# A change to a kernel

A Trainium2 kernel in Tile for eight cores. Each change is traced through the code before it is run; then its result is given, and at the end why.

## The inputs

From the reference program:

~~~python
D_MODEL = 1024
BATCH = 1
SEQ = 2048
DEPTH = 1
CTX_LEN = 256
GRID_W = 64
HG_HEADS = 8
HG_HEAD_DIM = 128
HG_WIDTH = HG_HEADS * HG_HEAD_DIM
CONV_GROUPS = 8
CONV_WIDTH = 1024
CONV_K = 3
MIX_WIDTH = HG_WIDTH + CONV_WIDTH
HG_COLS = 5 * HG_WIDTH
CONV_COLS = 4 * CONV_WIDTH
IN_COLS = HG_COLS + CONV_COLS
CHUNK = 64
EPS = 1e-6
kernel_name = 'hymba_hgrn2_shortconv_prefix_dit'
_drawn_inputs = setup_float32
def setup_float32(seed: int = 0) -> dict:
    key = jax.random.key(0)
    ks = jax.random.split(key, 13)
    f32 = jnp.float32
    x = jax.random.normal(ks[0], (BATCH, SEQ, D_MODEL), f32)
    c = jax.random.normal(ks[1], (BATCH, D_MODEL), f32)
    ctx = jax.random.normal(ks[2], (BATCH, CTX_LEN, D_MODEL), f32)
    c_ctx = jax.random.normal(ks[3], (D_MODEL,), f32)
    norm_w = 1.0 + 0.02 * jax.random.normal(ks[4], (DEPTH, D_MODEL), f32)
    w_ada = 0.5 * D_MODEL ** -0.5 * jax.random.normal(ks[5], (DEPTH, D_MODEL, 3 * D_MODEL), f32)
    b_ada = 0.02 * jax.random.normal(ks[6], (DEPTH, 3 * D_MODEL), f32)
    w_in = D_MODEL ** -0.5 * jax.random.normal(ks[7], (DEPTH, D_MODEL, IN_COLS), f32)
    hg_lb_logits = 0.1 * jax.random.normal(ks[8], (2, DEPTH + 1, HG_WIDTH), f32)
    hg_onorm_w = 1.0 + 0.02 * jax.random.normal(ks[9], (DEPTH, HG_HEAD_DIM), f32)
    conv_w = CONV_K ** -0.5 * jax.random.normal(ks[10], (DEPTH, CONV_K, CONV_WIDTH), f32)
    w_out = MIX_WIDTH ** -0.5 * jax.random.normal(ks[11], (DEPTH, MIX_WIDTH, D_MODEL), f32)
    final_norm_w = 1.0 + 0.02 * jax.random.normal(ks[12], (D_MODEL,), f32)
    return {'x': x, 'c': c, 'ctx': ctx, 'c_ctx': c_ctx, 'norm_w': norm_w, 'w_ada': w_ada,
            'b_ada': b_ada, 'w_in': w_in, 'hg_lb_logits': hg_lb_logits, 'hg_onorm_w': hg_onorm_w,
            'conv_w': conv_w, 'w_out': w_out, 'final_norm_w': final_norm_w}
def setup_float32(seed=0):
    import zlib
    import numpy as np
    out = dict(_drawn_inputs(seed))
    spreads = {}
    factors = {'ctx': 64.0,
     'c_ctx': 64.0,
     'norm_w': 6.53,
     'b_ada': 2.905,
     'hg_lb_logits': 33.684,
     'hg_onorm_w': 64.0,
     'final_norm_w': 8.357}
    for name, (base, spread) in spreads.items():
        noise = np.random.default_rng([zlib.crc32(name.encode()), seed]).standard_normal(out[name].shape)
        drawn = base * np.exp(spread * noise) if base else spread * noise
        out[name] = __import__('jax').numpy.asarray(drawn.astype(out[name].dtype))
    for name, factor in factors.items():
        out[name] = (out[name] * factor).astype(out[name].dtype)
    return out
def setup_inputs():
    return {k: jnp.asarray(v).astype(jnp.bfloat16) for k, v in setup_float32(0).items()}
~~~

## The kernel

This version passes the check below. Parts that the changes do not touch are left out, as marked.

~~~python
from concourse import mybir
import concourse.bass as bass
from concourse.masks import make_identity
from concourse.libnrt import (
    PhysicalAddress,
    get_dma_mask_from_physical,
    logical_to_physical_core_id,
)
BF = mybir.dt.bfloat16
F32 = mybir.dt.float32
I32 = mybir.dt.int32
U16 = mybir.dt.uint16
A = mybir.AluOpType
AF = mybir.ActivationFunctionType
EPS = 1e-6
MESH = ("core_a", "core_b", "hbm")
GROUPS = [list(range(8))]
def input_shard_spec():
    return {
        "w_ada": (None, None, MESH),
        "b_ada": (None, MESH),
        "hg_lb_logits": (None, None, MESH),
        "conv_w": (None, None, MESH),
    }
def kernel(tc, ins, outs):
    nc = tc.nc
    out = outs[0]
    V, G, S, PE, SY = nc.vector, nc.gpsimd, nc.scalar, nc.tensor, nc.sync
    pid = SY.partition_id()
# ... lines 30 to 33 left out
    ):
        def bank(tag, name, dt=F32, n=512):
            return pp.tile([128, n], dt, name=name, tag=tag)
        S.preload_act_table_set("silu_and_others")
        crow = cst.tile([16, 128], BF, name="crow")
        brow = cst.tile([11, 128], BF, name="brow")
        rows = cst.tile([8, 128], BF, name="rows")
        xo = [cst.tile([128, 1024], BF, name=f"xo{h}", tag=f"xo{h}") for h in range(2)]
        xc = cst.tile([32, 1024], BF, name="xc", tag="xc")
        def load_x(h):
            for gg in range(2):
                SY.dma_start(out=xo[h][64 * gg:64 * gg + 64, :],
                             in_=ins["x"][0, bass.ds(pid * 64 + 512 * (2 * h + gg), 64), :])
        wada = cst.tile([128, 8, 384], BF, name="wada", tag="ycv0")
        wav = ins["w_ada"][0].rearrange("(k p) c -> p k c", p=128)
        S.dma_start(out=wada[:, 0:4], in_=wav[:, 0:4])
        load_x(0)
        SY.dma_start(out=wada[:, 4:8], in_=wav[:, 4:8])
        load_x(1)
        G.dma_start(out=crow[0:8, :], in_=ins["c"][0].rearrange("(k p) -> k p", p=128))
        G.dma_start(out=crow[8:16, :], in_=ins["c_ctx"][:].rearrange("(k p) -> k p", p=128))
        G.dma_start(out=brow[3:11, :], in_=ins["norm_w"][0].rearrange("(k p) -> k p", p=128))
        G.dma_start(out=brow[0:3, :], in_=ins["b_ada"][0].rearrange("(k p) -> k p", p=128))
        W = [cst.tile([128, 8, 128], BF, name=f"W{j}", tag=f"W{j}") for j in range(9)]
        wv = ins["w_in"][0].rearrange("(k p) (j c) -> p j k c", p=128, j=9)
        wo = [None] + [cst.tile([128, 4, 1024], BF, name=f"wo{q_}") for q_ in range(1, 4)]
        wos = cst.tile([128, 4, 4, 128], BF, name="wos", tag="ycv0")
        woc = ins["w_out"][0].rearrange("(q k p) c -> p q k c", p=128, k=4)
        def load_w(j, after=None, k0=0):
            if after is not None:
                V.tensor_copy(out=W[j][0:1, k0, 0:1], in_=after)
            return SY.dma_start(out=W[j][:, k0:], in_=wv[:, j, k0:, bass.ds(pid * 128, 128)])
        load_w(2)
        load_w(3)
        SY.dma_start(out=rows[0:4, :], in_=ins["hg_lb_logits"][:, :, :].rearrange("a b p -> (a b) p"))
        SY.dma_start(out=rows[4:7, :], in_=ins["conv_w"][0])
        SY.dma_start(out=rows[7:8, :], in_=ins["hg_onorm_w"][:, :])
        ident = cst.tile([128, 128], BF, name="ident")
        make_identity(nc, ident[:])
        ones = cst.tile([128, 128], BF, name="ones")
        V.memset(ones[:], 1.0)
        mhalf = cst.tile([128, 4], F32, name="mhalf")
        V.memset(mhalf[:], -0.5)
        eps1 = cst.tile([128, 1], F32, name="eps1")
        V.memset(eps1[:], EPS)
        ip = cst.tile([128, 32], I32, name="ip")
        it = cst.tile([128, 32], I32, name="it")
# ... lines 81 to 86 left out
        def keep_warm(n, rhs):
            for _ in range(n):
                PE.matmul(warm[:, 0:rhs.shape[-1]], lhsT=ones[:], rhs=rhs, start=True, stop=True)
        ssq = cst.tile([128, 3, 2], F32, name="ssq")
        rr = cst.tile([128, 3], F32, name="rr")
        junk = cst.tile([128, 1024], BF, name="junk", tag="X0")
        hs = [cst.tile([128, 8, 2, 64], BF, name=f"hs{h}", tag=f"hs{h}") for h in range(2)] + [cst.tile([128, 8, 32], BF, name="hs2")]
        hT = [cst.tile([128, 8, 512 if g < 4 else 256], BF, name=f"hT{g}", tag=f"hT{g}") for g in range(5)]
        ada = cst.tile([128, 8, 6], F32, name="ada")
        cols = cst.tile([128, 43], F32, name="cols")
        ada1 = cst.tile([128, 3, 2], F32, name="ada1")
        sc = cst.tile([128, 2, 8], BF, name="sc")
        xs = xo + [xc]
        def sumsq(h):
            n, x = (128, xo[h]) if h < 2 else (32, xc)
            w = 512 if h == 0 else 1024
            S.activation(out=junk[0:n, 0:w], in_=x[:, 0:w], func=AF.Square, scale=1.0 / 32, accum_out=ssq[0:n, h, 0:1])
            if h:
                return
            V.scalar_tensor_tensor(out=junk[0:n, 512:1024], in0=x[:, 512:1024], scalar=1.0 / 1024, in1=x[:, 512:1024],
                                   op0=A.mult, op1=A.mult, accum_out=ssq[0:n, h, 1:2])
        def rsq(h):
            n = 128 if h < 2 else 32
            sl = slice(h, h + 1)
            G.tensor_scalar(out=rr[0:n, sl], in0=ssq[0:n, h, 0:1], scalar1=ssq[0:n, h, 1:2] if h == 0 else 0.0,
                            scalar2=EPS, op0=A.add, op1=A.add)
            G.tensor_tensor(out=rr[0:n, sl], in0=rr[0:n, sl], in1=mhalf[0:n, 0:1], op=A.pow)
        def spread(h):
            n = 128 if h < 2 else 32
            dg = dgs[h] = wk.tile([128, 128], BF, name="dg", tag="dg", bufs=2)
            V.tensor_scalar(out=dg[0:n, 0:n], in0=ident[0:n, 0:n], scalar1=rr[0:n, h:h + 1], scalar2=None, op0=A.mult)
# ... lines 118 to 135 left out
        def share(g):
            src = hs[g // 2][:, :, g % 2, :] if g < 4 else hs[2][:]
            if g < 2:
                return [cc.remote_dma_broadcast_einops(hT[g][:, 4 * i:4 * i + 4], src[:, 4 * i:4 * i + 4],
                                                       remote_sem=cc.sems[(g, 9 + g)[i]], repeat="R p k t -> S p k (R t)")
                        for i in range(2)]
            return cc.remote_dma_broadcast_einops(hT[g][:], src, remote_sem=cc.sems[g], repeat="R p k t -> S p k (R t)")
        def arrive(g, inc):
            if g < 2:
                for i in range(2):
                    cc.wait_inc(cc.sems[(g, 9 + g)[i]], inc[i], acquire=[hT[g][:, 4 * i:4 * i + 4]])
            else:
                cc.wait_inc(cc.sems[g], inc, acquire=[hT[g][:]])
        def modulate(g):
            v = 0 if g < 4 else 1
            for k in range(8):
                x = hT[g][:, k]
                if g == 0 and k > 6:
                    S.activation(out=x, in_=x, func=AF.Identity, scale=gs[:, v, k:k + 1], bias=sh[:, v, k:k + 1])
                else:
                    (G if g == 4 else V).tensor_scalar(out=x, in0=x, scalar1=gs[:, v, k:k + 1], scalar2=sh[:, v, k:k + 1],
                                    op0=A.mult, op1=A.add)
        acc = tc.collective(replica_groups=GROUPS, shared_outs=[ada[:]] + [t[:] for t in hT + wo[1:]], sems=11)
        cc = acc.__enter__()
        pc0 = bank("tp", "pc0", BF, 1024)
        PE.transpose(pc0[:, 0:16], crow[:, :], ident[0:16, 0:16])
        sumsq(0)
        S.activation(out=sc[:].rearrange("p a k -> p (a k)"), in_=pc0[:, 0:16], func=AF.Silu)
# ... lines 164 to 169 left out
        pcb = bank("lv", "pcb", BF, 1024)
        PE.transpose(pcb[:, 0:11], brow[:, :], ident[0:11, 0:11])
        spread(0)
        V.tensor_copy(out=cols[:, 32:43], in_=pcb[:, 0:11])
        V.tensor_tensor(out=ada1[:], in0=pada[:, 0:6].rearrange("p (b v) -> p b v", b=3),
                        in1=cols[:, 32:35].unsqueeze(2).broadcast_to([128, 3, 2]), op=A.add)
        inc = cc.remote_dma_broadcast_einops(
            ada[:], ada1[:].rearrange("p b v -> p (b v)"), remote_sem=cc.sems[5], repeat="R p f -> S p R f")
        sumsq(1)
        rsq(1)
        normalise(0)
        i0 = share(0)
        V.tensor_copy(out=xc[0:1, 0:1], in_=hs[0][0:1, 7, 0, 0:1])
        SY.dma_start(out=xc[:], in_=ins["ctx"][0, bass.ds(pid * 32, 32), :])
        spread(1)
        normalise(1)
        cc.wait_inc(cc.sems[5], inc, acquire=[ada[:]])
        adav = ada[:].rearrange("p r (b v) -> p v (r b)", v=2)
        gs = cst.tile([128, 2, 8], F32, name="gs")
        sh = cst.tile([128, 2, 8], F32, name="sh")
        for v in range(2):
            V.scalar_tensor_tensor(out=gs[:, v, :], in0=adav[:, v, 8:16], scalar=1.0,
                                   in1=cols[:, 35:43], op0=A.add, op1=A.mult)
            V.tensor_copy(out=sh[:, v, :], in_=adav[:, v, 0:8])
        keep_warm(2, xo[0][:, 0:512])
        i1, i2 = share(1), share(2)
        arrive(0, i0)
        modulate(0)
        load_w(0, hs[1][0:1, 7, 0, 0:1])
        pcol = bank("lv", "pcol", BF, 1024)
        PE.transpose(pcol[:, 0:8], rows[:, :], ident[0:8, 0:8])
        V.tensor_copy(out=cols[:, 24:32], in_=pcol[:, 0:8])
        fa = cst.tile([128, 2], F32, name="fa")
        fb = cst.tile([128, 2], F32, name="fb")
        dl = cst.tile([128, 2], F32, name="dl")
        lg = cols[:, 24:28].rearrange("p (a b) -> p a b", b=2)
        V.tensor_tensor(out=dl[:], in0=lg[:, :, 0], in1=lg[:, :, 1], op=A.subtract)
        S.activation(out=dl[:], in_=dl[:], func=AF.Tanh, scale=0.5)
        V.tensor_scalar(out=fb[:], in0=dl[:], scalar1=-0.25, scalar2=0.25, op0=A.mult, op1=A.add)
        V.tensor_scalar(out=fa[:], in0=dl[:], scalar1=0.25, scalar2=0.75, op0=A.mult, op1=A.add)
        i3 = share(3)
        load_w(1, hT[0][0:1, 0, 0:1])
        arrive(1, i1)
        modulate(1)
        V.tensor_scalar(out=ip[:], in0=ip[:], scalar1=31, scalar2=None, op0=A.bitwise_and)
        V.tensor_tensor(out=ip[:], in0=ip[:], in1=it[:], op=A.bitwise_xor)
        masks = cst.tile([128, 5, 32], U16, name="masks")
# ... lines 217 to 219 left out
        for j in (4, 7, 5, 8, 6):
            wl = load_w(j, hT[1][0:1, 0, 0:1])
        V.tensor_copy(out=wos[0:1, 0, 0, 0:1], in_=hT[1][0:1, 0, 0:1])
        for q_ in range(4):
            SY.dma_start(out=wos[:, q_], in_=woc[:, q_, :, bass.ds(pid * 128, 128)])
        fnw = {n: cst.tile([128, 1024 // n], BF, name=f"fnw{n}") for n in (2, 4)}
        with tc.issue_after(wl.ins):
            for n in (2, 4):
                for c in range(n):
                    SY.dma_start(out=fnw[n][128 // n * c:128 // n * (c + 1), :],
                                 in_=ins["final_norm_w"][1024 // n * c:1024 // n * (c + 1)].unsqueeze(0).broadcast_to([128 // n, 1024 // n]))
        gcol = cst.tile([128, 1], F32, name="gcol")
        res = {}
        xr1 = cst.tile([128, 1024], BF, name="xr1", tag="xo1")
        xr = [xr1[:, 0:512], xr1[:, 512:1024], cst.tile([128, 512], BF, name="xr2", tag="hs0")]
        with tc.issue_after(wl.ins):
            for i, p in enumerate(((2, None), (3, None), (0, 0), (0, 1))):
                nt = 2 if p[1] is None else 4
                m, w = 128 // nt, 1024 // nt
                res[p] = xr[i][:, 0:w] if i < 2 else xr[2][:, 256 * (i - 2):256 * (i - 1)]
                for c in range(nt):
                    SY.dma_start(out=res[p][m * c:m * c + m, :],
                                 in_=ins["x"][0, bass.ds(pid * 64 + 512 * p[0] + m * (p[1] or 0), m), w * c:w * c + w])
        SY.dma_start(out=gcol[:], in_=ada[:].rearrange("p r f -> p (r f)")[:, bass.ds(pid * 2 + 32, 1)])
        NCH = (8, 8, 2)
        th, T, T16, K, Q, q, VT = [], [], [], [], [], [], []
        KA = cst.tile([128, 2, 2, 128, 8], BF, name="KA", tag="KA")
        QA = cst.tile([128, 2, 2, 128, 8], BF, name="QA", tag="QA")
        for h in range(3):
            n = NCH[h]
            T.append([cst.tile([128, 2, 128 >> l, n], F32, name=f"T{h}{l}", tag=f"T{n}_{l}", bufs=2 if l == 7 else 1) for l in range(8)])
            th.append([T[h][0][:, d] for d in range(2)])
            T16.append([cst.tile([128, 2, 128 >> l, n], BF, name=f"Tb{h}{l}", tag=f"Tb{n}_{l}") for l in range(7)])
            K.append(KA[:, h] if h < 2 else cst.tile([128, 2, 128, n], BF, name="K2"))
            VT.append(cst.tile([128, n, 128], BF, name=f"VT{h}"))
            if h < 2:
                Q.append(QA[:, h])
                q.append(cst.tile([128, 128, n], BF, name=f"q{h}", tag="q", bufs=2))
        def place(g):
            return (g // 2, 4 * (g % 2), 4) if g < 4 else (2, 0, 2)
        pend, ready, turn = [], [], [0]
        def block(name, steps, evac):
            turn[0] ^= 1
            tag = ("pj", "cj")[turn[0]]
            while sum(t == tag for t, _, _ in pend) > 1:
                flush(1)
            ps = bank(tag, name)
            for u in steps(ps):
                u()
                yield
            pend.append((tag, name, lambda: evac(ps)))
        def flush(n=None):
            for _ in range(len(pend) if n is None else n):
                _, name, ev = pend.pop(0)
                ev()
                ready.append(name)
        def cols_of(j, g):
            n = 512 if g < 4 else 256
            def steps(ps):
                return [lambda k=k: PE.matmul(ps[:, 0:n], lhsT=W[j][:, k, :], rhs=hT[g][:, k, :],
                                              start=(k == 0), stop=(k == 7)) for k in range(8)]
            return steps
        def zblock(g, d):
            h, c0, n = place(g)
            def evac(ps):
                f = th[h][d][:, :, c0:c0 + n]
                S.activation(out=f.rearrange("p t c -> p c t"),
                             in_=ps[:, 0:128 * n].rearrange("p (c t) -> p c t", t=128), func=AF.Tanh, scale=0.5)
                S.activation(out=f, in_=f, func=AF.Identity, scale=fb[:, d:d + 1], bias=fa[:, d:d + 1])
            return block(f"z{g}{d}", cols_of(2 + d, g), evac)
        def qblock(g):
            h, c0, n = place(g)
            def evac(ps):
                S.activation(out=q[h][:, :, c0:c0 + n].rearrange("p t c -> p c t"),
                             in_=ps[:].rearrange("p (c t) -> p c t", t=128), func=AF.Copy)
            return block(f"q{g}", cols_of(0, g), evac)
        def vblock(g):
            h, c0, n = place(g)
            def steps(ps):
                def unit(i, k0):
                    for k in range(k0, k0 + 4):
                        PE.matmul(ps[:, i * 128:(i + 1) * 128], lhsT=hT[g][:, k, 128 * i:128 * i + 128],
                                  rhs=W[1][:, k, :], start=(k == 0), stop=(k == 7))
                return [lambda i=i, k0=k0: unit(i, k0) for i in range(n) for k0 in (0, 4)]
            def evac(ps):
                S.activation(out=VT[h][:, c0:c0 + n, :].rearrange("p c v -> p (c v)"), in_=ps[:, 0:128 * n], func=AF.Copy)
            return block(f"v{g}", steps, evac)
        def kprep(h):
            for d in range(2):
                V.tensor_scalar(out=K[h][:, d], in0=th[h][d], scalar1=-1.0, scalar2=1.0, op0=A.mult, op1=A.add)
        def tree(h, eng=None):
            for l in range(7):
                src = T[h][l][:].rearrange("p d (b e) c -> p (d b) e c", e=2)
                G.tensor_tensor(out=T[h][l + 1][:].rearrange("p d b c -> p (d b) c"),
                                in0=src[:, :, 0, :], in1=src[:, :, 1, :], op=A.mult)
                if eng is not None and l < 6:
                    eng.tensor_copy(out=T16[h][l + 1][:], in_=T[h][l + 1][:])
        def cast(h, l):
            if l > 6:
                return
            S.activation(out=T16[h][l][:], in_=T[h][l][:], func=AF.Copy)
        def scale_blocks(h, l, arr, d, e):
            n, c = NCH[h], 1 << l
            x = arr[:, :, :, :].rearrange("p m (b e i) c -> p m b e i c", e=2, i=c)
            t = T16[h][l][:].rearrange("p d (b e) c -> p d b e c", e=2)
            dT, dA = d
            nb = 64 >> l
            a = x[:, dA, :, e]
            return V.tensor_tensor(out=a, in0=a,
                            in1=t[:, dT, :, 1 - e, :].unsqueeze(2).broadcast_to([128, nb, c, n]), op=A.mult)
        def update_k(h, l):
            scale_blocks(h, l, K[h], (0, 0), 0)
            scale_blocks(h, l, K[h], (1, 1), 1)
        def update_q(h, l):
            scale_blocks(h, l, Q[h], (0, 1), 1)
            scale_blocks(h, l, Q[h], (1, 0), 0)
        def interleaved(arr, l, j, ch):
            c = 1 << l
            full = arr[:]
            pstride = full.ap[0][0]
            off = full.offset + (32 * j) * 8 + ch
            return bass.AP(full.tensor, off, [[pstride, 128], [2 * c * 8, 16 // c], [128 * 8 + c * 8, 2], [8, c]])
        def merged(arr, l):
            c = 1 << l
            full = arr[:]
            x = cst.tile([128, 8, 128], BF, name="X", tag=f"X{l % 2}")
            S.activation(
                out=x[:].rearrange("p c (b e i) -> p c b e i", e=2, i=c), func=AF.Copy,
                in_=bass.AP(full.tensor, full.offset,
                            [[full.ap[0][0], 128], [1, 8], [2 * c * 8, 64 // c], [128 * 8 + c * 8, 2], [8, c]]))
            return x
        At = []
        def intra(h, nfs):
            At.append(cst.tile([128, 8, 128], BF, name=f"At{h}"))
            at = At[h]
            D = wk.tile([128, 8, 32], BF, name="D", tag="D", bufs=2)
            kd = cst.tile([128, 8, 128], BF, name="kd", tag="xc")
# ... lines 357 to 372 left out
            for l in range(5):
# ... lines 374 to 381 left out
                for ch in range(8):
                    for j in range(4):
                        PE.matmul(ps[32 * j:32 * j + 32, 32 * ch:32 * ch + 32], lhsT=x[:, ch, 32 * j:32 * j + 32],
                                  rhs=interleaved(Q[h], l, j, ch), start=True, stop=True, tile_position=(0, 32 * j))
                V.copy_predicated(out=D[:], mask=masks[:, l, :].unsqueeze(1).broadcast_to([128, 8, 32]),
                                  data=ps[:, 0:256].rearrange("p (c t) -> p c t", t=32))
                update_q(h, l)
# ... lines 389 to 396 left out
            for ch in range(8):
                for j in range(4):
                    b = slice(32 * j, 32 * j + 32)
                    o = slice(32 * (j ^ 1), 32 * (j ^ 1) + 32)
                    PE.matmul(ps[b, 32 * ch:32 * ch + 32], lhsT=x[:, ch, b], rhs=Q[h][:, (j & 1) ^ 1, o, ch],
                              start=True, stop=True, tile_position=(0, 32 * j))
            for j in range(4):
                b = slice(32 * j, 32 * j + 32)
# ... lines 405 to 413 left out
            for ch in range(8):
                for j in range(4):
# ... lines 416 to 418 left out
                    PE.matmul(ps[b, 64 * ch:64 * ch + 64], lhsT=x[:, ch, b], rhs=Q[h][:, 1 - e, o, ch],
                              start=True, stop=True, tile_position=(0, 32 * j))
            for e in range(2):
                b = slice(64 * e, 64 * e + 64)
# ... lines 423 to 427 left out
        KT = [cst.tile([128, 2, n, 128], BF, name=f"KT{h}", tag=f"KT{n}", bufs=1 if n == 2 else 2) for h, n in enumerate(NCH)]
        def ktrans(h):
            n = NCH[h]
            for d in range(2):
                ps = bank("tp", f"kt{h}{d}", BF, 1024)
                for ch in range(n):
                    PE.transpose(ps[:, ch * 128:(ch + 1) * 128], K[h][:, d, :, ch], ident[:])
                o = KT[h][:, d].rearrange("p c k -> p (c k)")
                if d == 0:
                    S.activation(out=o, in_=ps[:, 0:128 * n], func=AF.Copy)
                else:
                    V.tensor_copy(out=o, in_=ps[:, 0:128 * n])
        St = [[cst.tile([128, 8, 128], BF, name=f"St{d}{h}") for h in range(2)] for d in range(2)]
        sctx = cst.tile([128, 2, 128], BF, name="sctx")
        def state(d, c):
            return St[d][c // 8][:, c % 8, :]
        h_done = [False]
        def ubank(d, chunks):
            ps = bank(("tp", "lv" if h_done[0] else "tp")[d], f"u{d}c{chunks[0]}")
            for i, c in enumerate(chunks):
                if c == (15, 0)[d]:
                    continue
                h, ch = (2, c - 16) if c >= 16 else (c // 8, c % 8)
                PE.matmul(ps[:, 128 * i:128 * i + 128], lhsT=KT[h][:, d, ch, :], rhs=VT[h][:, ch, :], start=True, stop=True)
            return ps
        def decay(d, c):
            h, ch = (2, c - 16) if c >= 16 else (c // 8, c % 8)
            return T[h][7][:, d, 0, ch:ch + 1]
        def ctx_states():
            for d in range(2):
                order = ((16, 17), (17, 16))[d]
                ps = ubank(d, order)
                V.tensor_copy(out=sctx[:, d, :], in_=ps[:, 0:128])
                V.scalar_tensor_tensor(out=state(d, 0 if d == 0 else 15), in0=sctx[:, d, :], scalar=decay(d, order[1]),
                                       in1=ps[:, 128:256], op0=A.mult, op1=A.add)
        def chain(plan):
            banks = [ubank(d, ch) for d, ch in plan]
            for i in range(4):
                for (d, ch), ps in zip(plan, banks):
                    c = ch[i]
                    nx = c + 1 if d == 0 else c - 1
                    if 0 <= nx <= 15:
                        V.scalar_tensor_tensor(out=state(d, nx), in0=state(d, c), scalar=decay(d, c),
                                               in1=ps[:, 128 * i:128 * i + 128], op0=A.mult, op1=A.add)
        yhg = [cst.tile([128, 8, 64], BF, name=f"yhg{g}") for g in range(4)]
        ycv = [cst.tile([128, 8, 64], BF, name=f"ycv{g}", tag="ycv0" if g == 2 else f"ycv{g}") for g in range(4)]
        sg = [cst.tile([128, 512], BF, name=f"sg{g}", tag=f"sg{g}") for g in range(4)]
        def slot(y, g):
            return y[g][:]
        def byrank(a):
            return a.rearrange("p (r i) -> p r i", i=64)
        pos, rs = {}, {}
        rb = [wk.tile([128, 2, 4], BF, name=f"rb{h}") for h in range(2)]
        def outputs(g):
            h, c0 = g // 2, 4 * (g % 2)
            po = pos[g] = bank("lv", f"po{g}")
            for i in range(4):
                ch, c = c0 + i, 4 * g + i
                o = po[:, i * 128:(i + 1) * 128]
                PE.matmul(o, lhsT=VT[h][:, ch, :], rhs=At[h][:, ch, :], start=True, stop=False)
                PE.matmul(o, lhsT=state(0, c), rhs=Q[h][:, 1, :, ch], start=False, stop=False)
                PE.matmul(o, lhsT=state(1, c), rhs=Q[h][:, 0, :, ch], start=False, stop=True)
            sq = wk.tile([128, 512], BF, name="sq", tag="sq", bufs=2)
            S.activation(out=sq[:], in_=po[:], func=AF.Square)
            yield
            p2 = bank("tp", f"pss{g}")
            for i in range(4):
                PE.matmul(p2[:, i:i + 1], lhsT=sq[:, 128 * i:128 * i + 128], rhs=ones[:, 0:1], start=True, stop=True)
            r4 = wk.tile([128, 4], F32, name="r4", tag="r4", bufs=2)
            V.tensor_scalar(out=r4[:], in0=p2[:, 0:4], scalar1=1.0 / 128, scalar2=EPS, op0=A.mult, op1=A.add)
            G.tensor_tensor(out=rb[h][:, g % 2], in0=r4[:], in1=mhalf[:], op=A.pow)
            yield
        def spread_norms(h):
            dr = tc.dram_tile([128, 8], BF, name=f"dr{h}")
            rs[h] = wk.tile([128, 128, 2, 4], BF, name="rs", tag="rs", bufs=1)
            SY.dma_start(out=dr[:, :], in_=rb[h][:].rearrange("p g i -> p (g i)"))
            SY.dma_start(out=rs[h][:].rearrange("p t g i -> p (t g i)"),
                         in_=dr[:, :].flatten().unsqueeze(0).broadcast_to([128, 1024]))
        def normed(g):
            y1 = wk.tile([128, 512], BF, name="y1", tag="y1", bufs=1)
            V.scalar_tensor_tensor(out=y1[:].rearrange("p (i t) -> p i t", i=4), in0=pos[g][:].rearrange("p (i t) -> p i t", i=4),
                                   scalar=cols[:, 31:32], in1=rs[g // 2][:, :, g % 2, :].rearrange("p t i -> p i t"),
                                   op0=A.mult, op1=A.mult)
            V.tensor_tensor(out=slot(yhg, g), in0=byrank(y1[:]), in1=byrank(sg[g][:]), op=A.mult)
            send(0, g)
        up = [cst.tile([128, 8, 66], BF, name=f"up{i}") for i in range(2)]
        for u in up:
            V.memset(u[:, :, 0:1], 0.0)
            V.memset(u[:, :, 65:66], 0.0)
        def conv(g):
            cg = wk.tile([128, 512], BF, name="cg", tag="cg", bufs=2)
            sl = wk.tile([128, 512], BF, name="sl", tag="sl", bufs=2)
            u = up[g % 2]
            a = [wk.tile([128, 8, 64], BF, name=f"cva{t}", tag=f"cva{t}", bufs=1) for t in range(3)]
            def e_cg(ps):
                S.activation(out=cg[:], in_=ps[:], func=AF.Copy)
            def e_h(ps):
                V.tensor_tensor(out=u[:, :, 1:65], in0=ps[:].rearrange("p (r w) -> p r w", w=64),
                                in1=cg[:].rearrange("p (r w) -> p r w", w=64), op=A.mult)
                for t in range(2):
                    S.activation(out=a[t][:], in_=u[:, :, t:t + 64], func=AF.Copy, scale=cols[:, 28 + t:29 + t])
                V.tensor_scalar(out=a[2][:], in0=u[:, :, 2:66], scalar1=cols[:, 30:31], scalar2=None, op0=A.mult)
            def e_gate(ps):
                S.activation(out=sl[:], in_=ps[:], func=AF.Silu)
                V.tensor_tensor(out=a[0][:], in0=a[0][:], in1=a[1][:], op=A.add)
                V.tensor_tensor(out=a[0][:], in0=a[0][:], in1=a[2][:], op=A.add)
            def e_bg(ps):
                bv = wk.tile([128, 512], BF, name="bv", tag="bv", bufs=2)
                V.tensor_tensor(out=bv[:], in0=ps[:], in1=a[0][:].rearrange("p r w -> p (r w)"), op=A.mult)
                V.tensor_tensor(out=slot(ycv, g), in0=byrank(bv[:]), in1=byrank(sl[:]), op=A.mult)
                if g < 2 and not opened:
                    held.append(g)
                else:
                    send(1, g)
            for j, ev in ((7, e_cg), (5, e_h), (8, e_gate), (6, e_bg)):
                yield from block(f"c{j}g{g}", cols_of(j, g), ev)
        def gate(g):
            def evac(ps):
                S.activation(out=sg[g][:], in_=ps[:], func=AF.Silu)
            return block(f"g{g}", cols_of(4, g), evac)
        yart = [[cst.tile([128, 2, 8, 64], BF, name=f"yar{b}{h}", tag=f"W{2 * b + h}") for h in range(2)] for b in range(2)]
        yar = [[yart[b][g // 2][:, g % 2] for g in range(4)] for b in range(2)]
        incs = {}
        opened, held = [], []
        def link(b, g):
            if b == 1 and g < 2:
                return fcc, fcc.sems[4 + g]
            return ycc, ycc.sems[4 * b + g]
        def send(b, g):
            c, sem = link(b, g)
            incs[b, g] = c.remote_dma_broadcast_einops(yar[b][g][:], (yhg, ycv)[b][g][:], remote_sem=sem,
                                                       rearrange="R p S f -> S p R f")
        def recv(b, g):
            c, sem = link(b, g)
            c.wait_inc(sem, incs[b, g], acquire=[yar[b][g][:]])
        order = tc.manual_schedule(engines={mybir.EngineType.PE, mybir.EngineType.Activation,
                                            mybir.EngineType.Pool, mybir.EngineType.DVE})
# ... lines 565 to 592 left out
        def fill(n):
            return [next(stream, "end") for _ in range(n)][-1] != "end"
        def until(name):
            while name not in ready:
                if not any(nm == name for _, nm, _ in pend):
                    next(stream, None)
                else:
                    flush()
        pcs, s2s, sent, rooted = {}, {}, [], []
        def tiles(p):
            return 2 if p[1] is None else 4
        def opart(p, b):
            g, sub = p
            nt = tiles(p)
            m, w = 128 // nt, 1024 // nt
            lo = 0 if sub is None else 32 * sub
            h, gg = g // 2, g % 2
            first = p not in pcs
            if first:
                pcs[p] = bank(("cj", "pj")[gg] if h else "lv", f"pc{g}{sub}")
            def mm(lhsT, rhs, start, stop):
                for c in range(nt):
                    PE.matmul(pcs[p][m * c:m * c + m, 0:w], lhsT=lhsT, rhs=rhs(slice(w * c, w * c + w)),
                              start=start, stop=stop, tile_position=(0, m * c))
            direct = p in res
            if first and not direct:
                mm(ident[:, 64 * gg + lo:64 * gg + lo + m], lambda cs: xo[h][:, cs], True, False)
                yield
            for r in range(8):
                mm(yar[b][g][:, r, lo:lo + m], lambda cs: wo[2 * b + r // 4][:, r % 4, cs], first and direct and r == 0, r == 7 and not first)
                yield
        def square(p):
            w = 1024 // tiles(p)
            s2 = s2s[p] = wk.tile([128, 2], F32, name="s2", tag="s2", bufs=2)
            if p in res:
                y = cst.tile([128, 512], F32, name="y", tag=("hs1", "W4")[len(sent) % 2])
                V.tensor_tensor(out=y[:, 0:w], in0=pcs[p][:, 0:w], in1=res[p], op=A.add)
                pcs[p] = y
            S.activation(out=junk2[:, 0:w], in_=pcs[p][:, 0:w], func=AF.Square, accum_out=s2[:, 0:1])
            if p == (1, 1):
                yw = s2s[p, "w"] = cst.tile([128, 256], BF, name="yw", tag="hs1")
                V.tensor_tensor(out=yw[:, 0:w], in0=pcs[p][:, 0:w], in1=fnw[tiles(p)][:], op=A.mult)
        def final(p):
            return fin[p[0]][:] if p[1] is None else fin[p[0]][:, p[1]]
        def stats(p):
            w, s2 = 1024 // tiles(p), s2s[p]
            pq = bank("tp", f"pq{p[0]}{p[1]}")
            PE.matmul(pq[:, 0:1], lhsT=fold[tiles(p)], rhs=s2[:, 0:1], start=True, stop=True)
            if rooted:
                S.activation(out=s2[:, 1:2], in_=pq[:, 0:1], func=AF.Sqrt, scale=1.0 / 1024, bias=eps1[:])
                V.reciprocal(out=s2[:, 1:2], in_=s2[:, 1:2])
            else:
                V.tensor_scalar(out=s2[:, 1:2], in0=pq[:, 0:1], scalar1=1.0 / 1024, scalar2=EPS, op0=A.mult, op1=A.add)
                G.tensor_tensor(out=s2[:, 1:2], in0=s2[:, 1:2], in1=mhalf[:, 0:1], op=A.pow)
        def scale(p):
            w, s2 = 1024 // tiles(p), s2s[p]
            if (p, "w") in s2s:
                V.tensor_scalar(out=final(p)[:, 0, :], in0=s2s[p, "w"][:, 0:w], scalar1=s2[:, 1:2], scalar2=None, op0=A.mult)
                return
            V.scalar_tensor_tensor(out=final(p)[:, 0, :], in0=pcs[p][:, 0:w], scalar=s2[:, 1:2], in1=fnw[tiles(p)][:],
                                   op0=A.mult, op1=A.mult)
        def finish(p):
            stats(p)
            scale(p)
        def collect(p):
            g, sub = p
            nt = tiles(p)
            m = 128 // nt
            r_ = fcc.sems[(2, 3, 0, 1)[g] if not sub else 6 + g]
            for arm in tc.SwitchCoreId([mybir.EngineType.Pool], n=128):
                r = arm.logical % 8
                base = arm.logical - r
                t = logical_to_physical_core_id(base)
                pa = PhysicalAddress.from_phys(t)
                mask = get_dma_mask_from_physical(int(arm) % 128, t)
                if r:
                    fcc.remote_dma(final(p)[:, r, :], final(p)[:, 0, :], remote_sem=r_, pid=pa.pnc, routing_id=pa.rid,
                                   dma_engine_mask=mask)
                else:
                    tot = sum(bin(get_dma_mask_from_physical(logical_to_physical_core_id(base + s), t)).count("1")
                              for s in range(1, 8))
                    fcc.wait_inc(r_, tot, acquire=[final(p)])
                    if p == (1, 1):
                        for c in range(2, nt):
                            store(G, p, c)
            sent.append(p)
        def store(eng, p, c):
            nt, w = tiles(p), 1024 // tiles(p)
            o = out[0, 512 * p[0]:512 * p[0] + 512, w * c:w * c + w].rearrange("(r s i) j -> s i r j", s=nt // 2, r=8)[p[1] or 0]
            eng.dma_start(out=o, in_=final(p)[128 // nt * c:128 // nt * (c + 1), :, :])
        def drive(it, n=None):
            k = 0
            while (n is None or k < n) and next(it, "end") != "end":
                k += 1
        until("z10")
        sumsq(2)
        rsq(2)
        arrive(2, i2)
        modulate(2)
        until("z11")
        cast(0, 0)
        kprep(0)
# ... lines 695 to 703 left out
        until("q1")
        started = False
        for l in intra(0, (8, 8, 8, 8, 10, 10, 12)):
            if not started and l >= 4 and "z31" in ready:
                started = True
                kprep(1)
                G.tensor_copy(out=T16[1][0][:], in_=T[1][0][:])
# ... lines 711 to 713 left out
        wo[0] = cst.tile([128, 4, 1024], BF, name="wo0", tag="T8_0")
        dgf = wk.tile([128, 128], BF, name="dgf")
        gbc = cst.tile([128, 128], BF, name="gbc")
        for l in intra(1, (8,) * 7):
# ... lines 718 to 723 left out
            if l == 1:
                V.tensor_scalar(out=dgf[:], in0=ident[:], scalar1=gcol[:, 0:1], scalar2=None, op0=A.mult)
                for k in range(2):
                    update_k(2, k)
            if l == 2:
                pg = bank("tp", "pg")
                PE.matmul(pg[:, 0:128], lhsT=ones[:], rhs=dgf[:], start=True, stop=True)
                S.activation(out=gbc[:], in_=pg[:, 0:128], func=AF.Copy)
                for k in range(2, 5):
                    update_k(2, k)
            if l == 3:
                for k in range(5, 7):
                    update_k(2, k)
                V.tensor_tensor(out=wos[:].rearrange("p q k c -> p (q k) c"), in0=wos[:].rearrange("p q k c -> p (q k) c"),
                                in1=gbc[:].unsqueeze(1).broadcast_to([128, 16, 128]), op=A.mult)
                iw = [cc.remote_dma_broadcast_einops(wo[q_][:], wos[:, q_], remote_sem=cc.sems[5 + q_],
                                                     repeat="R p k c -> S p k (R c)") for q_ in (1, 2, 3)]
                for q_ in (1, 2, 3):
                    cc.wait_inc(cc.sems[5 + q_], iw[q_ - 1], acquire=[wo[q_][:]])
            if l == 4:
                ktrans(2)
# ... lines 745 to 752 left out
        acc.__exit__(None, None, None)
        ybl = tc.collective(replica_groups=GROUPS, shared_outs=[yart[0][0][:], yart[0][1][:], yart[1][1][:], wo[0][:]], sems=9)
        ycc = ybl.__enter__()
        iw0 = ycc.remote_dma_broadcast_einops(wo[0][:], wos[:, 0], remote_sem=ycc.sems[8], repeat="R p k c -> S p k (R c)")
        ktrans(1)
        fill(8)
        flush()
        chain([(0, (4, 5, 6, 7))])
        fill(4)
        h_done[0] = True
        chain([(1, (15, 14, 13, 12)), (0, (8, 9, 10, 11))])
        flush()
# ... lines 765 to 768 left out
        fill(4)
        h_done[0] = False
        def rest():
            for c in ((7, 6, 5, 4), (3, 2, 1, 0)):
                chain([(1, c)])
                yield
        def run(gens, nf):
            gens = list(gens)
            while gens:
                for it in list(gens):
                    if next(it, "end") == "end":
                        gens.remove(it)
                        continue
                    flush()
                    fill(nf)
# ... lines 784 to 793 left out
        spread_norms(0)
        ycc.wait_inc(ycc.sems[8], iw0, acquire=[wo[0][:]])
        foldt = cst.tile([128, 2, 128], F32, name="fold", tag="X0")
        fold = {2: foldt[:, 0], 4: foldt[:, 1]}
        junk2 = cst.tile([128, 512], BF, name="junk2", tag="X1")
        for c in range(2):
            V.tensor_copy(out=fold[2][:, 64 * c:64 * c + 64], in_=ident[:, 0:64])
            V.tensor_tensor(out=fold[2][:, 64 * c:64 * c + 64], in0=fold[2][:, 64 * c:64 * c + 64], in1=ident[:, 64:128], op=A.add)
        for c in range(4):
            V.tensor_tensor(out=fold[4][:, 32 * c:32 * c + 32], in0=fold[2][:, 0:32], in1=fold[2][:, 32:64], op=A.add)
# ... lines 804 to 810 left out
        normed(1)
        square((2, None))
        flush()
        recv(0, 3)
        recv(1, 3)
        drive(opart((3, None), 0))
        it = opart((3, None), 1)
        drive(it, 2)
        stats((2, None))
        for b, g in ((0, 0), (0, 1)):
            recv(b, g)
        ybl.__exit__(None, None, None)
        fin = [cst.tile([128, 2, 8, 256] if g < 2 else [128, 8, 512], BF, name=f"fin{g}", tag=("KA", "QA", "hT2", "hT3")[g])
               for g in range(4)]
        with tc.collective(replica_groups=GROUPS, shared_outs=[yart[1][0][:]] + [t[:] for t in fin], sems=8) as fcc:
            opened.append(1)
            for g in held:
                send(1, g)
            scale((2, None))
            collect((2, None))
            drive(it)
            square((3, None))
            until("c6g1")
            finish((3, None))
            collect((3, None))
            S.preload_act_table_set("sqrt_and_others")
            rooted.append(1)
            recv(1, 0)
            last = None
            for p in ((0, 0), (0, 1), (1, 0), (1, 1)):
                if p == (1, 0):
                    recv(1, 1)
                for b in (0, 1):
                    it = opart(p, b)
                    if b == (last in res) and last is not None:
                        drive(it, 5 if b else 8)
                        finish(last)
                        collect(last)
                        last = None
                    drive(it)
                square(p)
                last = p
            finish(last)
            collect(last)
            with tc.If(pid == 0):
                for p in sent:
                    for c in range(2 if p == (1, 1) else tiles(p)):
                        store(SY, p, c)
        order.__exit__(None, None, None)
~~~

## The check

Each version is built for the chip and then run in the instruction-level simulator with its race detector on. The run must end, and the outputs must be finite and agree with the reference within bounds. A version can fail by a data race, a semaphore race, a deadlock, NaN or inf, wrong values, a read of memory that it has not written, or a refusal by the build. The simulator fills memory that was never written with NaN and refuses most reads of bytes that still belong to an earlier tile. Tile gives a tile its slot at its first write; tiles of one tag take their slots in the order in which the code first writes them, while other ready work may be reordered; a deadlock over slots is found when the kernel is built. The race detector takes semaphore waits and drains, with what follows from them, as order. Queue order serves between TensorE's matmuls and transposes, except in the row-tile case below; on another engine it does not order a compute instruction's write after an earlier compute instruction's read, whatever the distance. It also counts as data races, when nothing orders them, two engines on one PSUM bank and 32-partition quadrant, reads included; two matmuls from different row tiles of one tiling mode into one bank and quadrant; and two Pool instructions in which different Q7 cores both read or both write the same 16 partitions, the cores being counted from each operand's start partition. A wait on an engine's compute instruction covers its earlier compute instructions. Most reads of SBUF or PSUM bytes last written under another tensor's name are refused, padding included.

## Change 1, to the kernel above

~~~diff
--- before.py
+++ after.py
@@ -632,8 +632,11 @@
             if p == (1, 1):
                 yw = s2s[p, "w"] = cst.tile([128, 256], BF, name="yw", tag="hs1")
                 V.tensor_tensor(out=yw[:, 0:w], in0=pcs[p][:, 0:w], in1=fnw[tiles(p)][:], op=A.mult)
-        def final(p):
-            return fin[p[0]][:] if p[1] is None else fin[p[0]][:, p[1]]
+        def land(p, r):
+            g, sub = p
+            if g == 1:
+                return fq[sub][:] if r == 0 else fd[sub][r, :, :].rearrange("i (c j) -> c i j", c=4)
+            return fin[g][:, r, :] if sub is None else fin[g][:, sub, r, :]
         def stats(p):
             w, s2 = 1024 // tiles(p), s2s[p]
             pq = bank("tp", f"pq{p[0]}{p[1]}")
@@ -647,9 +650,9 @@
         def scale(p):
             w, s2 = 1024 // tiles(p), s2s[p]
             if (p, "w") in s2s:
-                V.tensor_scalar(out=final(p)[:, 0, :], in0=s2s[p, "w"][:, 0:w], scalar1=s2[:, 1:2], scalar2=None, op0=A.mult)
+                V.tensor_scalar(out=land(p, 0), in0=s2s[p, "w"][:, 0:w], scalar1=s2[:, 1:2], scalar2=None, op0=A.mult)
                 return
-            V.scalar_tensor_tensor(out=final(p)[:, 0, :], in0=pcs[p][:, 0:w], scalar=s2[:, 1:2], in1=fnw[tiles(p)][:],
+            V.scalar_tensor_tensor(out=land(p, 0), in0=pcs[p][:, 0:w], scalar=s2[:, 1:2], in1=fnw[tiles(p)][:],
                                    op0=A.mult, op1=A.mult)
         def finish(p):
             stats(p)
@@ -666,20 +669,32 @@
                 pa = PhysicalAddress.from_phys(t)
                 mask = get_dma_mask_from_physical(int(arm) % 128, t)
                 if r:
-                    fcc.remote_dma(final(p)[:, r, :], final(p)[:, 0, :], remote_sem=r_, pid=pa.pnc, routing_id=pa.rid,
-                                   dma_engine_mask=mask)
+                    src = land(p, 0)
+                    if g == 1:
+                        pass
+                    fcc.remote_dma(land(p, r), src, remote_sem=fcc.sems[8 + sub] if g == 1 and r > 3 else r_,
+                                   pid=pa.pnc, routing_id=pa.rid, dma_engine_mask=mask)
                 else:
-                    tot = sum(bin(get_dma_mask_from_physical(logical_to_physical_core_id(base + s), t)).count("1")
-                              for s in range(1, 8))
-                    fcc.wait_inc(r_, tot, acquire=[final(p)])
-                    if p == (1, 1):
-                        for c in range(2, nt):
-                            store(G, p, c)
+                    adds = [bin(get_dma_mask_from_physical(logical_to_physical_core_id(base + s), t)).count("1")
+                            for s in range(1, 8)]
+                    if g == 1:
+                        fcc.wait_inc(r_, sum(adds[:3]), acquire=[fd[sub][0:4]])
+                        fcc.wait_inc(fcc.sems[8 + sub], sum(adds[3:]), acquire=[fd[sub][4:8]])
+                    else:
+                        fcc.wait_inc(r_, sum(adds), acquire=[fin[g][:] if sub is None else fin[g][:, sub]])
             sent.append(p)
-        def store(eng, p, c):
+        def store(p):
+            g, sub = p
             nt, w = tiles(p), 1024 // tiles(p)
-            o = out[0, 512 * p[0]:512 * p[0] + 512, w * c:w * c + w].rearrange("(r s i) j -> s i r j", s=nt // 2, r=8)[p[1] or 0]
-            eng.dma_start(out=o, in_=final(p)[128 // nt * c:128 // nt * (c + 1), :, :])
+            if g == 1:
+                o = out[0, 512:1024, :].rearrange("(r s i) j -> s r i j", s=2, r=8)[sub]
+                SY.dma_start(out=o[0].rearrange("i (c j) -> c i j", c=4), in_=fq[sub][:])
+                SY.dma_start(out=o[1:4], in_=fd[sub][1:4])
+                SY.dma_start(out=o[4:8], in_=fd[sub][4:8])
+                return
+            for c in range(nt):
+                o = out[0, 512 * g:512 * g + 512, w * c:w * c + w].rearrange("(r s i) j -> s i r j", s=nt // 2, r=8)[sub or 0]
+                SY.dma_start(out=o, in_=(fin[g][:] if sub is None else fin[g][:, sub])[128 // nt * c:128 // nt * (c + 1), :, :])
         def drive(it, n=None):
             k = 0
             while (n is None or k < n) and next(it, "end") != "end":
@@ -820,9 +835,11 @@
         for b, g in ((0, 0), (0, 1)):
             recv(b, g)
         ybl.__exit__(None, None, None)
-        fin = [cst.tile([128, 2, 8, 256] if g < 2 else [128, 8, 512], BF, name=f"fin{g}", tag=("KA", "QA", "hT2", "hT3")[g])
-               for g in range(4)]
-        with tc.collective(replica_groups=GROUPS, shared_outs=[yart[1][0][:]] + [t[:] for t in fin], sems=8) as fcc:
+        fin = {g: cst.tile([128, 2, 8, 256] if g == 0 else [128, 8, 512], BF, name=f"fin{g}", tag=t)
+               for g, t in ((0, "KA"), (2, "hT2"), (3, "hT3"))}
+        fq = [cst.tile([128, 256], BF, name=f"fq{i}", tag=("Tb8_1", "T8_2")[i]) for i in range(2)]
+        fd = [tc.dram_tile([8, 32, 1024], BF, name=f"fd{i}") for i in range(2)]
+        with tc.collective(replica_groups=GROUPS, shared_outs=[yart[1][0][:]] + [t[:] for t in fin.values()] + [t[1:8] for t in fd], sems=10) as fcc:
             opened.append(1)
             for g in held:
                 send(1, g)
@@ -831,10 +848,10 @@
             drive(it)
             square((3, None))
             until("c6g1")
+            S.preload_act_table_set("sqrt_and_others")
+            rooted.append(1)
             finish((3, None))
             collect((3, None))
-            S.preload_act_table_set("sqrt_and_others")
-            rooted.append(1)
             recv(1, 0)
             last = None
             for p in ((0, 0), (0, 1), (1, 0), (1, 1)):
@@ -854,6 +871,5 @@
             collect(last)
             with tc.If(pid == 0):
                 for p in sent:
-                    for c in range(2 if p == (1, 1) else tiles(p)):
-                        store(SY, p, c)
+                    store(p)
         order.__exit__(None, None, None)
~~~

### Trace

1. The hunks in order.
   - `final(p)` becomes `land(p, r)`. For g = 1, row 0 is the SBUF tile `fq[sub]` and rows 1 to 7 are rows of the DRAM tile `fd[sub]`. Other groups keep `fin`.
   - `scale` writes `land(p, 0)`.
   - `collect` sends with `land(p, r)` as destination. For g = 1 and r > 3 it uses `fcc.sems[8 + sub]`, and core 0 waits twice.
   - `store(p)` covers a whole part, always on SY. For g = 1 it issues three DMAs. The Pool stores of (1, 1) go away.
   - `fin` loses entry 1 (tag QA). `fq` takes tags `Tb8_1` and `T8_2`, `fd` is [8, 32, 1024] BF in DRAM, and sems go from 8 to 10.
   - The sqrt preload and `rooted.append(1)` move ahead of `finish((3, None))`.
   - The closing loop calls `store(p)` once per part.

2. Does `land` keep the old addresses for g other than 1? (2, None) at r = 0 gives `fin[2][:, 0, :]`, a [128, 512] slice, as w = 512 requires. (0, 1) at r = 5 gives `fin[0][:, 1, 5, :]`, a [128, 256] slice. Both equal the old `final(p)[:, r, :]`, so these parts keep their destinations.

3. Are the semaphore indices free? The parts use 0 for (2, None), 1 for (3, None), 2 for (0, 0), 3 for (1, 0), 6 for (0, 1) and 7 for (1, 1). `link(1, g)` uses 4 and 5 for g < 2. The new ones are 8 and 9, and `sems=10` holds 0 to 9. No semaphore has two uses.

4. Do the counts match? `adds[s - 1]` belongs to sender s. `sum(adds[:3])` takes s = 1, 2, 3, and `sum(adds[3:])` takes s = 4 to 7. The sender at r = 3 fails `r > 3` and signals `r_`; the sender at r = 4 signals `sems[8 + sub]`. Sender 7 is in the second sum. Each target counts every increment of its own senders, so neither wait can be met early or left short by this division.

5. Who writes `fq` before it is read? For (1, 0), `scale` runs `V.scalar_tensor_tensor(out=land(p, 0), in0=pcs[p][:, 0:w], ...)` with w = 256, filling all [128, 256] of `fq[0]`. For (1, 1), `V.tensor_scalar` fills `fq[1]` from `yw`. One PSUM input is used in the first case and none in the second. Both outputs are SBUF. `finish(last)` precedes `collect(last)`, so the send on Pool and the store on SY follow by tracked dependence.

6. Do the borrowed slots fit, and are they free? `Tb8_1` held `T16[h][1]`, [128, 2, 64, 8] BF, 2048 bytes per partition. `T8_2` held [128, 2, 32, 8] F32, also 2048 bytes. `fq` needs 512. The printed readers of those tiles are `tree`, `cast` and `scale_blocks`, which run inside or before the two `intra` loops, while `fq` is first written after (0, 1). No printed line writes those tags in between. `fq` is only a source of remote DMAs, so no peer writes its slot, and it needs no entry in `shared_outs` (as with `ada1` and `hs`). Lines 804 to 810 are left out and are not guessed at.

7. Is the DRAM addressing right? `fd[sub][r]` is [32, 1024], and `"i (c j) -> c i j"` with c = 4 gives [4, 32, 256]. The source is [128, 256]. `opart` puts column block c on partitions 32c to 32c + 31, so partition 32c + i holds row i, columns 256c on. Flattened, source order is (c, i, j), equal to the destination order, with 32768 elements each. The output view `"(r s i) j -> s r i j"` with s = 2, r = 8 has i = 32, and `[sub]` selects rows 64r + 32·sub + i, the same rows as the old store. `o[1:4]` and `fd[sub][1:4]` are both [3, 32, 1024]; the second slice is [4, 32, 1024]. The values land in their places.

8. Is the rank difference between [4, 32, 256] and [128, 256] fatal? It occurs in the send and in the first store, and `if g == 1: pass` leaves `src` unchanged. The Trainium skill's DMA page says an SBUF-side pattern must not step whole partitions in a non-leading dim. Here the SBUF side keeps its 128 partitions in dim 0 and the split is on the DRAM side, the form that page recommends. Whether the builder demands equal shapes rather than equal counts is not shown. This stays a residual risk of H.

9. May a remote DMA end in HBM? The Trainium skill's page on hangs counts "a remote DMA into HBM" among remote writes, so the destination kind exists. No crossbar transpose is issued nearby in the printed lines. `tc.dram_tile` is already used for `dr`, where a write is followed by a read under tracking.

10. What orders the reads of `fd`? The waits acquire `fd[sub][0:4]` and `fd[sub][4:8]`. SY reads `[1:4]` and `[4:8]`, both inside the acquired ranges, on core 0 only. Row 0 of `fd` is never written and never read. The first acquire reaches row 0 while `shared_outs` lists `t[1:8]`. No printed line requires an acquire to lie inside the shared range, but a check of that kind would be another route to H. Different senders write different rows, so those writes do not overlap.

11. Does the removal of Pool's stores lose an order? They read `final(p)` after the Pool wait on the same arm. SY now follows that wait through the acquire. Output rows and column blocks of the parts are disjoint: for (2, None) c covers 0 and 1, for (0, ·) 0 to 3, and g = 1 writes full rows once. Nothing is stored twice or omitted.

12. Does the earlier preload break an activation? Between the old and new place stand only `finish` and `collect` of (3, None). `stats` now takes the `rooted` branch: `S.activation(... AF.Sqrt, scale=1.0 / 1024, bias=eps1[:])`, then `V.reciprocal`. It computes the same 1/sqrt(mean + eps) as the pow. `eps1` is set at the start and `fold[2]` exists. `until("c6g1")` has already emptied the last printed Silu conv blocks. `s2[:, 1:2]` is written by ScalarE and read by VectorE, a dependence Tile carries with a semaphore.

13. Could the order deadlock? Core 0's Pool waits twice per g = 1 part, after all cores reach `collect` in the same sequence. Senders 1 to 7 wait for nothing from that part. SY stores follow `sent`, those of `fin` and `fd` each after its own acquire. No cycle appears.

14. Weighing: the counts, indices, rows and slots agree, and every read has a writer ordered before it. The riskiest new access is the remote write of `fq` into `fd[sub][r]` and its readback, closed by the two `fcc.wait_inc` calls whose acquires cover rows 1 to 7. What remains is a builder refusal over the unequal ranks or the row-0 acquire, which the printed lines do not establish. The forecast is a pass.

Verdict before the run: it passes the check (chance of passing: 64 in 100).

### Result

The version passed the check.

## Why change 1 passed

A near version read memory that it had not written, or went out of bounds:

~~~text
concourse.bass_interp.WorkerFailure: Worker process crashed during simulation: 1 (exit code 1)
Worker 1 raised ValueError: fq0_2084: access pattern [[32768, 4], [256, 128], [1, 256]] at element offset 0, with 2-byte elements, spans bytes [0, 65536) of each partition, counted from the tensor's first byte there, but the tensor's bytes there are [0, 2048). On trn2 a run past the end does not wrap into the next partition: it lands on whatever is allocated after the tensor in the same one. Keep the access inside the tensor, or allocate one tensor that covers the whole range
~~~

From that version to this one (the hunks that bear on the fault; 7 others are left out):

~~~diff
--- before.py
+++ after.py
@@ -643,5 +636,5 @@
             g, sub = p
             if g == 1:
-                return fq[sub, r // 4][:, r % 4, :]
+                return fq[sub][:] if r == 0 else fd[sub][r, :, :].rearrange("i (c j) -> c i j", c=4)
             return fin[g][:, r, :] if sub is None else fin[g][:, sub, r, :]
         def stats(p):
@@ -692,8 +688,8 @@
             nt, w = tiles(p), 1024 // tiles(p)
             if g == 1:
-                for q_ in range(2):
-                    t0 = 512 + 256 * sub + 128 * q_
-                    SY.dma_start(out=out[0, t0:t0 + 128, :].rearrange("(i r) (c j) -> c i r j", r=4, c=4),
-                                 in_=fq[sub, q_][:].rearrange("(c i) r j -> c i r j", c=4))
+                o = out[0, 512:1024, :].rearrange("(r s i) j -> s r i j", s=2, r=8)[sub]
+                SY.dma_start(out=o[0].rearrange("i (c j) -> c i j", c=4), in_=fq[sub][:])
+                SY.dma_start(out=o[1:4], in_=fd[sub][1:4])
+                SY.dma_start(out=o[4:8], in_=fd[sub][4:8])
                 return
             for c in range(nt):
@@ -842,6 +838,7 @@
         fin = {g: cst.tile([128, 2, 8, 256] if g == 0 else [128, 8, 512], BF, name=f"fin{g}", tag=t)
                for g, t in ((0, "KA"), (2, "hT2"), (3, "hT3"))}
-        fq = {(i // 2, i % 2): cst.tile([128, 4, 256], BF, name=f"fq{i}", tag=("T8_1", "Tb8_0", "Tb8_1", "T8_2")[i]) for i in range(4)}
-        with tc.collective(replica_groups=GROUPS, shared_outs=[yart[1][0][:]] + [t[:] for t in [*fin.values(), *fq.values()]], sems=10) as fcc:
+        fq = [cst.tile([128, 256], BF, name=f"fq{i}", tag=("Tb8_1", "T8_2")[i]) for i in range(2)]
+        fd = [tc.dram_tile([8, 32, 1024], BF, name=f"fd{i}") for i in range(2)]
+        with tc.collective(replica_groups=GROUPS, shared_outs=[yart[1][0][:]] + [t[:] for t in fin.values()] + [t[1:8] for t in fd], sems=10) as fcc:
             opened.append(1)
             for g in held:
~~~

The change most easily breaks in the new `store` for g = 1, whose 128-partition SBUF rows are c blocks of 32. The near version split them on the SBUF side: `in_=fq[sub, q_][:].rearrange("(c i) r j -> c i r j", c=4)`. Its tile was `[128, 4, 256]`, so one partition row is 1024 elements. Dim 0 then steps 32 × 1024 = 32768 elements with count 4, and i and r merge into `[256, 128]`. That is the message's `[[32768, 4], [256, 128], [1, 256]]`: 128 × 256 × 2 = 65536 bytes per partition, against a tensor row of 2048. The tensor is named `fq0`; the store is the likely access, the only printed one with that pattern.

The rule is on the Trainium skill's DMA and SBUF pages: the partition comes from dim 0 alone, later dims run inside the partition, and blocking belongs on the DRAM side or in separate DMAs. The message says that a run past the end does not wrap into the next partition.

This version keeps `in_=fq[sub][:]`, 128 partitions in dim 0, and puts the split on DRAM: `o[0].rearrange("i (c j) -> c i j", c=4)`. The remote send does likewise with `fd[sub][r, :, :].rearrange("i (c j) -> c i j", c=4)`. The other seven ranks' rows go from `fd[sub]` to `out`, DRAM on both sides. Core 0's reads wait because the two `acquire` ranges cover rows 1 to 7.

On a chip. No chip run of this version is shown, and a pass in the simulator leaves that open.

The trace in hindsight. The forecast was right. Step 8 decided it: the SBUF side "keeps its 128 partitions in dim 0", with the split in DRAM.

Step 11, "after the Pool wait on the same arm" and "SY now follows that wait", and step 13, "Core 0's Pool waits twice", are false: `fcc.wait_inc` by default executes nothing and holds no engine; SY's own reads of the acquired `fd` rows wait for the counts.

Step 6, "`fq` is only a source of remote DMAs", is false: core 0's `store` reads it too. That leaves the absence from `shared_outs` sound.

The pass settles the doubts of steps 8 and 10: unequal ranks with equal element counts, and an acquire reaching row 0 outside `t[1:8]`, were accepted. Step 6 rested partly on left-out lines for the old tiles' last readers.

To carry over. When a store or send is reshaped to regroup SBUF partitions, write out the SBUF-side access pattern in elements: dim 0 must hold all the partitions, and any split into blocks must stand on the DRAM side or be made with separate DMAs.
